# A change to a kernel

A Trainium2 kernel in Tile. Each change is traced through the code before it is run; then its result is given, and at the end why.

## The inputs

From the reference program:

~~~python
D_MODEL = 1024
BATCH = 1
SEQ = 256
DEPTH = 2
HEAD_DIM = 64
N_MIXERS = 4
GROUP_WIDTH = D_MODEL // N_MIXERS
N_GROUP_HEADS = GROUP_WIDTH // HEAD_DIM
DIFF_HALF = HEAD_DIM // 2
ROPE_THETA = 10000.0
MAX_POS_OFFSET = 4096
Q_BLOCK = 128
MOBA_BLOCK = 256
MOBA_TOPK = 3
MOBA_Q_BLOCK = 32
NSA_CMP_LEN = 32
NSA_CMP_STRIDE = 16
NSA_CMP_HIDDEN = 256
NSA_SEL_BLOCK = 64
NSA_SEL_TOPK = 16
NSA_WINDOW = 512
NSA_N_BRANCH = 3
D_FF = 3584
N_EXPERTS = 8
TOP_K = 2
MOE_ROW_BLOCK = 256
PLE_DIM = 256
LN_EPS = 1e-5
RMS_EPS = 1e-5
DEEPNORM_ALPHA = (2 * DEPTH) ** 0.25
DEEPNORM_BETA = (8 * DEPTH) ** -0.25
IN_SPLITS = (GROUP_WIDTH,) * 10 + (HEAD_DIM,) * 6 + (N_GROUP_HEADS * NSA_N_BRANCH,)
N_IN = sum(IN_SPLITS)
kernel_name = 'hymba_style_sb_diff_moba_nsa_deepnorm_moe'
_drawn_inputs = setup_inputs
def setup_inputs(seed: int = 0) -> dict:
    key = jax.random.key(seed)
    ks = jax.random.split(key, 24)
    f32 = jnp.float32
    n_dense = (DEPTH + 1) // 2
    n_moe = DEPTH // 2
    def nrm(k, shape, scale):
        return jax.random.normal(k, shape, f32) * scale
    offsets = jax.random.randint(ks[2], (BATCH, 1), 0, MAX_POS_OFFSET, dtype=jnp.int32)
    return {
        'x': nrm(ks[0], (BATCH, SEQ, D_MODEL), 1.0),
        'p': nrm(ks[1], (DEPTH, BATCH, SEQ, PLE_DIM), 1.0),
        'positions': offsets + jnp.arange(SEQ, dtype=jnp.int32)[None, :],
        'w_in': nrm(ks[3], (DEPTH, D_MODEL, N_IN), D_MODEL ** -0.5),
        'w_out': nrm(ks[4], (DEPTH, D_MODEL, D_MODEL), D_MODEL ** -0.5 * DEEPNORM_BETA),
        'ln_mix_g': 1.0 + nrm(ks[5], (DEPTH, D_MODEL), 0.02),
        'ln_mix_b': nrm(ks[6], (DEPTH, D_MODEL), 0.02),
        'diff_lambda': nrm(ks[7], (DEPTH, 4, DIFF_HALF), 0.1),
        'diff_gain': 1.0 + nrm(ks[8], (DEPTH, HEAD_DIM), 0.02),
        'nsa_cmp_pos': nrm(ks[9], (DEPTH, 2, NSA_CMP_LEN, HEAD_DIM), 0.1),
        'nsa_cmp_w1': nrm(ks[10], (DEPTH, 2, NSA_CMP_LEN * HEAD_DIM, NSA_CMP_HIDDEN), (NSA_CMP_LEN * HEAD_DIM) ** -0.5),
        'nsa_cmp_w2': nrm(ks[11], (DEPTH, 2, NSA_CMP_HIDDEN, HEAD_DIM), NSA_CMP_HIDDEN ** -0.5),
        'ffn_w1': nrm(ks[12], (n_dense, D_MODEL, D_FF), D_MODEL ** -0.5),
        'ffn_w3': nrm(ks[13], (n_dense, D_MODEL, D_FF), D_MODEL ** -0.5),
        'ffn_w2': nrm(ks[14], (n_dense, D_FF, D_MODEL), D_FF ** -0.5 * DEEPNORM_BETA),
        'moe_router': nrm(ks[15], (n_moe, D_MODEL, N_EXPERTS), D_MODEL ** -0.5),
        'moe_w1': nrm(ks[16], (n_moe, N_EXPERTS, D_MODEL, D_FF), D_MODEL ** -0.5),
        'moe_w3': nrm(ks[17], (n_moe, N_EXPERTS, D_MODEL, D_FF), D_MODEL ** -0.5),
        'moe_w2': nrm(ks[18], (n_moe, N_EXPERTS, D_FF, D_MODEL), D_FF ** -0.5 * DEEPNORM_BETA),
        'ln_ffn_g': 1.0 + nrm(ks[19], (DEPTH, D_MODEL), 0.02),
        'ln_ffn_b': nrm(ks[20], (DEPTH, D_MODEL), 0.02),
        'ple_proj': nrm(ks[21], (DEPTH, PLE_DIM, D_MODEL), PLE_DIM ** -0.5),
        'ple_gate': nrm(ks[22], (DEPTH, D_MODEL, D_MODEL), D_MODEL ** -0.5),
    }
def setup_inputs(seed=0):
    import zlib
    import numpy as np
    out = dict(_drawn_inputs(seed))
    spreads = {}
    factors = {'diff_lambda': 3.629, 'diff_gain': 8.0, 'nsa_cmp_pos': 8.0}
    for name, (base, spread) in spreads.items():
        noise = np.random.default_rng([zlib.crc32(name.encode()), seed]).standard_normal(out[name].shape)
        drawn = base * np.exp(spread * noise) if base else spread * noise
        out[name] = __import__('jax').numpy.asarray(drawn.astype(out[name].dtype))
    for name, factor in factors.items():
        out[name] = (out[name] * factor).astype(out[name].dtype)
    return out
~~~

## The kernel

This version passes the check below. Parts that the changes do not touch are left out, as marked.

~~~python
import math
from contextlib import ExitStack
import numpy as np
import concourse.bass as bass
import concourse.tile as tile
from concourse import mybir
FT = mybir.dt.float32
FR = mybir.dt.float32r
BF = mybir.dt.bfloat16
I32 = mybir.dt.int32
U32 = mybir.dt.uint32
AF = mybir.ActivationFunctionType
OP = mybir.AluOpType
AX = mybir.AxisListType
S, D, DEPTH = 256, 1024, 2
NT = S // 128
KD = D // 128
N_IN = 2956
D_FF, N_EXP = 3584, 8
NFC = D_FF // 512
PLE = 256
ALPHA = (2 * DEPTH) ** 0.25
EPS = 1e-5
NEG = -1e30
NCMP = 15
PI = math.pi
MAGIC = 1.5 * 2.0 ** 23
RAW_BUFS = 4
EXTRA_RAW = 4
# ... lines 30 to 36 stand in the diff
        body(ctx, tc, nc, I, out)
def body(ctx, tc, nc, I, out):
    consts = ctx.enter_context(tc.tile_pool(name="consts", bufs=1))
    pers = ctx.enter_context(tc.tile_pool(name="pers", bufs=1))
    wpool = ctx.enter_context(tc.tile_pool(name="wpool", bufs=1))
    tmp_ctx = ExitStack()
    tmpc = tmp_ctx.enter_context(tc.tile_pool(name="tmpc", bufs=1, reuse_waits="tile"))
    psum = ctx.enter_context(tc.tile_pool(name="psum", bufs=1, space=bass.MemoryType.PSUM))
    def ps_tile(shape, tag, bufs):
        return psum.tile(shape, FT, tag=tag, name=tag, bufs=bufs)
    def acc():
        return ps_tile([128, 512], "acc", 4)
    def work():
        return ps_tile([128, 512], "wk", 4)
# ... lines 51 to 54 left out
            t = extra[0].tile([128, CHUNK], FT, tag="rawx", name="rawx", bufs=EXTRA_RAW)
# ... lines 56 to 71 left out
    def weights(src, shape):
        m = UNIT // shape[2]
        r = min(m * (CHUNK // (m * shape[2])), shape[1])
        for c in range(0, shape[1], r):
            raw = load_raw(src[:, c:c + r], [128, r, shape[2]])
            for u in range(0, r, m):
                wh, wl = split_unit(raw[:, u:u + m])
# ... lines 79 to 84 left out
    def split_sb(hi, lo, src):
        nc.scalar.activation(hi, src, AF.Copy)
        nc.vector.tensor_sub(lo, src, hi.bitcast(FT))
    def mm3(ps, xh, xl, wh, wl, first, last):
        nc.tensor.matmul(ps, xh, wh, start=first, stop=False)
        nc.tensor.matmul(ps, xl, wh, start=False, stop=False)
        nc.tensor.matmul(ps, xh, wl, start=False, stop=last)
    h = pers.tile([128, NT, D], FT, name="h")
    for t in range(NT):
        nc.sync.dma_start(h[:, t], I["x"][0, t * 128:(t + 1) * 128])
    rel = tmpc.tile([128, 128], I32, name="rel")
    nc.gpsimd.iota(rel, pattern=[[1, 128]], base=0, channel_multiplier=-1)
    ident = consts.tile([128, 128], FT, name="ident")
# ... lines 98 to 109 stand in the diff
    nc.vector.memset(negones, -1.0)
    before = consts.tile([128, 128], BF, name="before")
    nc.vector.tensor_scalar(before, rel, 0.0, None, op0=OP.is_gt)
    ones_b = consts.tile([128, 128], BF, name="ones_b")
    nc.vector.memset(ones_b, 1.0)
    shift = consts.tile([128, 2, 256], FT, name="shift")
    nc.vector.memset(shift, 0.0)
    nc.vector.tensor_scalar(shift[:, 0, :128], rel, -1.0, None, op0=OP.is_equal)
    sh1 = tmpc.tile([128, 256], I32, name="sh1")
    nc.gpsimd.iota(sh1, pattern=[[1, 256]], base=-127, channel_multiplier=-1)
    nc.vector.tensor_scalar(shift[:, 1], sh1, 0.0, None, op0=OP.is_equal)
    ciot = tmpc.tile([128, NT, 4, NCMP], I32, name="ciot")
    nc.gpsimd.iota(ciot, pattern=[[-128, NT], [0, 4], [16, NCMP]], base=31, channel_multiplier=-1)
# ... lines 123 to 129 stand in the diff
    one_c = consts.tile([128, 1], FT, name="one_c")
    nc.vector.memset(one_c, 1.0)
    fold = consts.tile([80, NCMP], FT, name="fold")
    fj = tmpc.tile([80, NCMP], FT, name="fj")
    nc.vector.tensor_scalar(fj, rel[:80, :NCMP], -64.0, None, op0=OP.is_equal)
    nc.vector.tensor_add(fold, fj, ident[:80, :NCMP])
    pos_i = tmpc.tile([128, NT], I32, name="pos_i")
# ... lines 137 to 157 left out
    sinB = consts.tile([128, NT, 2, 16], FT, name="sinB")
    cosC = consts.tile([128, NT, 2, 32], FT, name="cosC")
    sinC = consts.tile([128, NT, 2, 32], FT, name="sinC")
    for cs, sn, a, b in ((cosB, sinB, 0, 16), (cosC, sinC, 16, 48)):
        n = b - a
        for j in range(2):
            nc.scalar.activation(cs[:, :, j], absr[:, :, a:b], AF.Sin, bias=halfpi, scale=-1.0)
# ... lines 165 to 177 stand in the diff
    nc.tensor.transpose(pe_ps[:, :64], posenc, ident[:64, :64])
    posT = consts.tile([128, DEPTH, 2, 16], FT, name="posT")
    nc.vector.tensor_copy(posT, pe_ps[:, :64].rearrange("p (i c l) -> p i c l", i=DEPTH, c=2))
    dl = tmpc.tile([128, DEPTH, 4, 32], FT, name="dl")
    nc.sync.dma_start(dl.rearrange("p i a b -> p (i a b)"),
                      I["diff_lambda"].rearrange("i a b -> (i a b)").unsqueeze(0).to_broadcast([128, 256]))
    dg = tmpc.tile([128, DEPTH, 64], FT, name="dg")
# ... lines 185 to 189 left out
    nc.vector.tensor_reduce(lams, lamp, axis=AX.X, op=OP.add)
# ... lines 191 to 199 left out
    def turn_tile(src, n, hi, lo, t):
        ts = slice(t * 128, (t + 1) * 128)
        for k in range(0, n, 4):
            m = min(4, n - k)
            p = work().rearrange("p (a b) -> p a b", a=4)[:, :m]
            for j in range(m):
                nc.tensor.transpose(p[:, j], src[:, t, (k + j) * 128:(k + j + 1) * 128], ident)
            split_sb(hi[:, k:k + m, ts], lo[:, k:k + m, ts], p)
    def turned(n, tag, pool):
        return [pool.tile([128, n, S], FR, name=tag + c, tag=tag + c) for c in "hl"]
    def x_split(src, n, tag, pool=pers):
# ... lines 211 to 214 left out
    def linear(ps, xT, src, shape, between=None):
        parts = list(weights(src, shape))
        K = len(parts)
        for t in range(NT):
            if t and between is not None:
                between()
            ts = slice(t * 128, (t + 1) * 128)
            for k, (wh, wl) in enumerate(parts):
                for f, p in enumerate(ps[t]):
                    fs = slice(f * 512, f * 512 + p.shape[1])
                    mm3(p, xT[0][:, k, ts], xT[1][:, k, ts], wh[:, fs], wl[:, fs],
                        k == 0, k == K - 1)
    def ple_pre(i, pool):
        pp = pool.tile([128, NT, D], FT, name="pp")
        pt = pool.tile([128, NT, PLE], FT, name="pt", tag="pt")
        nc.sync.dma_start(pt, I["p"][i, 0].rearrange("(t p) d -> p t d", p=128))
        ph, pl = x_split(pt, PLE // 128, "pT", pool)
        ps = [[acc() for _ in range(2)] for _ in range(NT)]
        src = I["ple_proj"][i].rearrange("(k p) n -> p k n", p=128)
        for k, (wh, wl) in enumerate(weights(src, [128, 2, D])):
            for t in range(NT):
                ts = slice(t * 128, (t + 1) * 128)
                for f in range(2):
                    fs = slice(f * 512, (f + 1) * 512)
                    mm3(ps[t][f], ph[:, k, ts], pl[:, k, ts], wh[:, fs], wl[:, fs], k == 0, k == 1)
        for t in range(NT):
            for f in range(2):
                nc.scalar.activation(pp[:, t, f * 512:(f + 1) * 512], ps[t][f], AF.Copy)
        return pp
    def load_gb(g, b, pool):
        gb = pool.tile([128, 2, D], FT, name="gb", tag="gb", bufs=1)
        nc.sync.dma_start(gb[:, 0], g.unsqueeze(0).to_broadcast([128, D]))
        nc.sync.dma_start(gb[:, 1], b.unsqueeze(0).to_broadcast([128, D]))
        return gb
    def rsqrt(y, x, pool):
        n = x.shape[1]
        u = pool.tile([128, n], I32, name="nwu", tag="nwu", bufs=2)
        w = pool.tile([128, n], FT, name="nww", tag="nww", bufs=2)
        nc.vector.tensor_scalar(u, x.bitcast(I32), 1, None, op0=OP.logical_shift_right)
        nc.vector.tensor_scalar(y.bitcast(I32), u, -1.0, float(0x5F3759DF), op0=OP.mult, op1=OP.add)
        for _ in range(3):
# ... lines 256 to 297 stand in the diff
            ps = [acc() for _ in range(NT)]
            linear([[p] for p in ps], hT, I["ple_gate"][i].rearrange("(k p) n -> p k n", p=128)[:, :, fs],
                   [128, KD, 512])
            for t in range(NT):
                sg = pool.tile([128, 512], FT, name="sg", tag="sg", bufs=1)
                nc.scalar.activation(sg, ps[t], AF.Sigmoid)
                nc.vector.tensor_mul(sg, sg, pp[:, t, fs])
                nc.vector.tensor_add(h[:, t, fs], h[:, t, fs], sg)
    def mixer(i, hT):
        tab = tc.keep_in_program_order(nc.scalar.preload_act_table_set("natural_log_exp_and_others"))
        with tc.tile_pool(name=f"attn{i}", bufs=1, reuse_waits="tile") as ap, tc.issue_after(tab.ins):
            return mixer_body(i, hT, ap)
    def mixer_body(i, hT, ap):
        hh, hl = hT
# ... lines 312 to 320 left out
        def rope(dst, src, cs, sn, H, hd):
            half = hd // 2
            sh = [128, NT, H, hd]
            for t in range(NT):
                tmp = ap.tile([128, 512], FT, name="rtmp", tag="rtmp")
                tv = tmp[:, :H * hd].rearrange("p (h d) -> p h d", h=H)
                c = cs[:, t].rearrange("p j f -> p (j f)").unsqueeze(1).to_broadcast([128, H, hd])
                nc.vector.tensor_mul(dst[:, t], src[:, t], c)
                for j in range(2):
                    s = sn[:, t, j].unsqueeze(1).to_broadcast([128, H, half])
                    nc.vector.tensor_mul(tv[:, :, j * half:(j + 1) * half],
                                         src[:, t, :, (1 - j) * half:(2 - j) * half], s)
# ... lines 333 to 339 stand in the diff
            for t in range(NT):
# ... lines 341 to 347 stand in the diff
                    rs = slice(j * r, (j + 1) * r)
                    if j % 2:
                        nc.scalar.activation(pad[rs, :, j, ts], p[rs, 2:4], AF.Copy)
                    else:
                        nc.vector.tensor_copy(pad[rs, :, j, ts], p[rs, 2:4])
            return qT
        def scores(qT, kb):
            P0 = ap.tile([128, 4, 128], FT, name="P0", tag="P0", bufs=2)
            P1 = ap.tile([128, 4, 256], FT, name="P1", tag="P1", bufs=2)
# ... lines 357 to 363 stand in the diff
                                 start=False, stop=True, skip_group_check=True)
            nc.vector.tensor_reduce(mx[:, 0], s0, axis=AX.X, op=OP.max, negate=True)
            for a in range(4):
                nc.scalar.activation(P0[:, a], s0[:, a], AF.Exp, bias=mx[:, 0, a:a + 1],
# ... lines 368 to 377 stand in the diff
                    nc.scalar.activation(P1[:, n], s1[:, a], AF.Exp, bias=mx[:, 1, n:n + 1],
                                         accum_out=den[:, 1, n:n + 1])
            nc.vector.reciprocal(den, den)
            return P0, P1, den
        def p_transpose(P0, P1):
            PT = ap.tile([128, 3, 4, 128], FT, name="PT", tag="PT", bufs=2)
            for n, (src, off) in enumerate(((P0, 0), (P1, 0), (P1, 128))):
# ... lines 385 to 400 left out
        def bc(x):
            return x.unsqueeze(3).to_broadcast([128, NT, 4, 64])
        mh, ml = {}, {}
        def finish(g, o):
            mh[g] = ap.tile([128, 2, S], FR, name="mh", tag="mh", bufs=4)
            ml[g] = ap.tile([128, 2, S], FR, name="ml", tag="ml", bufs=4)
            for t in range(NT):
# ... lines 408 to 420 stand in the diff
                              I["nsa_cmp_w2"][i].rearrange("c (a p) d -> p (c a) d", p=128))
        pjk = project(2560, 2956)
        gat = ap.tile([128, NT, 4, 3], FT, name="gat", tag="gat")
        gv = gat.rearrange("p t a g -> p t (a g)")
# ... lines 425 to 448 stand in the diff
            nc.vector.tensor_mul(den, den, gat[:, :, :, 1 + br])
            PT = p_transpose(P0, P1)
            o = pv(PT, lambda t, a: pjk[:, t, vc0:vc0 + 64])
            if br == 0:
                nc.vector.tensor_mul(mo, o, bc(den))
            else:
                tmp = ap.tile([128, NT, 4, 64], FT, name="otmp", tag="rtmp")
# ... lines 456 to 486 stand in the diff
        hexp = ap.tile([128, 2, 2, NCMP], FT, name="hexp", tag="hexp")
        nc.scalar.activation(hexp, hid, AF.Exp, scale=-1.0)
        nc.vector.tensor_scalar(hexp, hexp, 1.0, None, op0=OP.add)
        nc.vector.reciprocal(hexp, hexp)
        hsil = ap.tile([128, 2, 2, NCMP], FT, name="hsil", tag="hsil")
        nc.vector.tensor_mul(hsil, hexp, hid)
        kvp = work()
# ... lines 494 to 500 left out
        for j in range(2):
            rs = slice(64 * j, 64 * j + 64)
# ... lines 503 to 506 left out
        sc = scp[:, :NT * 4 * NCMP].rearrange("p (t a n) -> p t a n", t=NT, a=4)
        nc.tensor.matmul(scp[:, :NT * 4 * NCMP], ident_b, mask_c.rearrange("p t a n -> p (t a n)"),
                         start=True, stop=False, skip_group_check=True)
        for t in range(NT):
            for b in range(2):
                nc.tensor.matmul(sc[:, t, 2 * b:2 * b + 2], dqT[:, b, t * 128:(t + 1) * 128], kcmp,
                                 start=False, stop=True, skip_group_check=True)
# ... lines 514 to 520 stand in the diff
        nc.scalar.activation(pcv, pcv, AF.Exp)
        cd = ap.tile([128, NT, 4], FT, name="cd", tag="cd")
        nc.vector.tensor_reduce(cd, pcv, axis=AX.X, op=OP.add)
        nc.vector.tensor_scalar(cd, cd, 1e-30, None, op0=OP.max)
        nc.vector.reciprocal(cd, cd)
        nc.vector.tensor_mul(cd, cd, gat[:, :, :, 0])
        pcp = work().rearrange("p (t a b) -> p t a b", t=NT, a=2)
# ... lines 528 to 544 left out
        qT = qk_transpose(rf[:, :, :256], rf[:, :, 256:], 0.125, pad2)
# ... lines 546 to 548 left out
        mo = out_tile()
# ... lines 550 to 558 left out
        qT = qk_transpose(rf[:, :, :256], rf[:, :, 256:], 32.0 ** -0.5, pad4)
# ... lines 560 to 569 left out
        mo = out_tile()
        sq = ap.tile([128, NT, 4, 64], FT, name="otmp", tag="rtmp")
        nc.scalar.activation(sq, o, AF.Square)
        ms = ap.tile([128, NT, 4], FT, name="ms", tag="ms")
        nc.vector.tensor_reduce(ms, sq, axis=AX.X, op=OP.add)
# ... lines 575 to 577 left out
        nc.vector.tensor_mul(mo, o, bc(mr))
        nc.vector.tensor_mul(mo, mo, gains[:, i][:, None, None, :].to_broadcast([128, NT, 4, 64]))
        finish(1, mo)
        pj = project(0, 512)
        kT = qk_transpose(pj[:, :, 256:], pj[:, :, :256], 0.125, pad2)
        zs = []
# ... lines 584 to 597 stand in the diff
                             start=False, stop=True, skip_group_check=True)
        zs.append(z)
        sp = ap.tile([128, 3, 512], FT, name="sp", tag="PT", bufs=2)
        for b in range(3):
            nc.scalar.activation(sp[:, b], zs[b], AF.Abs)
            nc.scalar.activation(sp[:, b], sp[:, b], AF.Exp, scale=-1.0)
            nc.scalar.activation(sp[:, b], sp[:, b], AF.Ln, bias=one_c)
# ... lines 605 to 607 left out
        for b in (2, 0, 1):
            nc.tensor.matmul(zs[b], negtri, sp[:, b], start=False, stop=True, skip_group_check=True)
            if b < 2:
                zv = zs[b].rearrange("p (a b) -> p a b", a=2)
                nc.tensor.matmul(zv[:, :, 128:], negones, sp1[:, 2 * b:2 * b + 2], start=False, stop=True,
                                 skip_group_check=True)
# ... lines 614 to 619 left out
            nc.tensor.matmul(o[:, 0, a], w0[:, a, :128], va0, start=True, stop=True)
            nc.tensor.matmul(o[:, 1, a], w0[:, a, 128:], va0, start=True, stop=False)
            nc.tensor.matmul(o[:, 1, a], w1[:, a], va1, start=False, stop=True)
# ... lines 623 to 628 stand in the diff
        for g in (3, 2):
            for k, (wh, wl) in enumerate(weights(wo[:, 2 * g:2 * g + 2], [128, 2, D])):
                for t in range(NT):
                    ts = slice(t * 128, (t + 1) * 128)
                    for f in range(2):
                        fs = slice(f * 512, (f + 1) * 512)
# ... lines 635 to 638 left out
        for t in range(NT):
            ts = slice(t * 128, (t + 1) * 128)
            for g in (1, 0):
                for k, (wh, wl) in enumerate(parts[g]):
                    for f in range(2):
                        fs = slice(f * 512, (f + 1) * 512)
# ... lines 645 to 647 left out
    def swiglu_dense(hT, w1d, w3d, w2d):
        hh, hl = hT
        with tc.tile_pool(name="ffn", bufs=1, reuse_waits="tile") as fp:
# ... lines 651 to 681 left out
            for c in range(NFC + 1):
# ... lines 683 to 690 left out
                    down(gT, c - 1)
                if c < NFC:
                    ps = up(w3d, c)
# ... lines 694 to 747 stand in the diff
            cnt = mp.tile([128, 1], FT, name="cnt")
            nc.vector.tensor_reduce(cnt, ps, axis=AX.X, op=OP.max)
# ... lines 750 to 756 stand in the diff
                oh = mp.tile([128, NT, 128], FR, name="oh", tag="oh", bufs=1)
                for t in range(NT):
                    nc.vector.tensor_scalar(oh[:, t], slots[:, base:base + 128], slot[:, t, e:e + 1], None,
                                            op0=OP.is_equal)
                xs = mp.tile([128, D], FT, name="xs", tag="xs", bufs=1)
                for f in range(2):
                    fs = slice(f * 512, (f + 1) * 512)
# ... lines 764 to 786 left out
            def up(wd, c, xT, between=None):
                ps = work()
                src = wd.rearrange("(k p) n -> p k n", p=128)[:, :, c * 512:(c + 1) * 512]
# ... lines 790 to 794 left out
            def put_back(y, ohT):
                for f in range(2):
                    fs = slice(f * 512, (f + 1) * 512)
                    yh = mp.tile([128, 512], FR, name="yh", tag="yh", bufs=1)
                    yl = mp.tile([128, 512], FR, name="yl", tag="yl", bufs=1)
                    split_sb(yh, yl, y[f])
                    for t in range(NT):
# ... lines 802 to 808 stand in the diff
                p = work().rearrange("p (a b) -> p a b", a=4)
                for j in range(4):
# ... lines 811 to 818 stand in the diff
                def turn_last():
                    nonlocal gT
                    if g is not None:
                        gT = turn(g)
                for n in range(len(steps) + 1):
                    if n:
                        pe, pc = steps[n - 1]
# ... lines 826 to 834 left out
                    if n:
                        for j, (wh, wl) in enumerate(weights_down(I["moe_w2"][0, pe], pc)):
                            for f in range(2):
                                fs = slice(f * 512, (f + 1) * 512)
                                mm3(y[pe][f], gT[0][:, j], gT[1][:, j], wh[:, fs], wl[:, fs],
                                    pc == 0 and j == 0, pc == NFC - 1 and j == 3)
                    if n < len(steps):
# ... lines 842 to 844 left out
                        if c == 3 and e + 1 < N_EXP:
                            got[e + 1] = gather(e + 1, base)
                    if n and pc == NFC - 1:
                        put_back(y[pe], got[pe][2])
            experts(0)
# ... lines 850 to 859 stand in the diff
        ps = mixer(i, hT)
# ... lines 861 to 875 stand in the diff
            hT = x_split(h, KD, "hT")
    nc.sync.dma_start(out[0].rearrange("(t p) d -> p t d", p=128), h)
_INS = ["x", "p", "positions", "w_in", "w_out", "ln_mix_g", "ln_mix_b", "diff_lambda", "diff_gain",
        "nsa_cmp_pos", "nsa_cmp_w1", "nsa_cmp_w2", "ffn_w1", "ffn_w3", "ffn_w2", "moe_router",
        "moe_w1", "moe_w3", "moe_w2", "ln_ffn_g", "ln_ffn_b", "ple_proj", "ple_gate"]
# ... lines 881 to 897 left out
~~~

## The check

Each version is built for the chip and then run in the instruction-level simulator with its race detector on. The run must end, and the outputs must be finite and agree with the reference within bounds. A version can fail by a data race, a semaphore race, a deadlock, NaN or inf, wrong values, a read of memory that it has not written, or a refusal by the build. The simulator fills memory that was never written with NaN and refuses most reads of bytes that still belong to an earlier tile. Tile gives a tile its slot at its first write; tiles of one tag take their slots in the order in which the code first writes them, while other ready work may be reordered; a deadlock over slots is found when the kernel is built.

## Change 1, to the kernel above

~~~diff
--- before.py
+++ after.py
@@ -30,7 +30,27 @@
 SPLIT_BUFS = 5
 UNIT = 1024
 CHUNK = 2048
+import collections as _c
+REC=_c.OrderedDict()
+class _P:
+    def __init__(s,p,name): s.p=p; s.n=name
+    def tile(s,shape,dt,**k):
+        import numpy as _n
+        b=int(_n.prod(shape[1:]))*(2 if dt==BF else 4)
+        key=(s.n,k.get('tag') or k.get('name'))
+        v=max(b,REC.get(key,(0,0))[0]); REC[key]=(v,max(k.get('bufs') or 1,REC.get(key,(0,0))[1]))
+        return s.p.tile(shape,dt,**k)
+class _TC:
+    def __init__(s,tc): s.__dict__['tc']=tc
+    def __getattr__(s,a): return getattr(s.tc,a)
+    def tile_pool(s,name=None,**k):
+        import contextlib
+        @contextlib.contextmanager
+        def f():
+            with s.tc.tile_pool(name=name,**k) as p: yield _P(p,name)
+        return f()
 def build(tc, I, out):
+    tc=_TC(tc)
     nc = tc.nc
     ctx = ExitStack()
     with ctx:
@@ -98,12 +118,10 @@
     nc.vector.tensor_scalar(ident, rel, 0.0, None, op0=OP.is_equal)
     ident_b = consts.tile([128, 128], BF, name="ident_b")
     nc.vector.tensor_scalar(ident_b, rel, 0.0, None, op0=OP.is_equal)
-    mask_q = consts.tile([128, 256], BF, name="mask_q")
-    nc.vector.memset(mask_q[:, :128], 0.0)
-    nc.vector.tensor_scalar(mask_q[:, 128:], rel, 0.0, NEG, op0=OP.is_gt, op1=OP.mult)
-    mask_k = consts.tile([128, 256], BF, name="mask_k")
-    nc.vector.tensor_scalar(mask_k[:, :128], rel, 0.0, NEG, op0=OP.is_le, op1=OP.mult)
-    nc.vector.memset(mask_k[:, 128:], 0.0)
+    mask_q = consts.tile([128, 128], BF, name="mask_q")
+    nc.vector.tensor_scalar(mask_q, rel, 0.0, NEG, op0=OP.is_gt, op1=OP.mult)
+    mask_k = consts.tile([128, 128], BF, name="mask_k")
+    nc.vector.tensor_scalar(mask_k, rel, 0.0, NEG, op0=OP.is_le, op1=OP.mult)
     negtri = consts.tile([128, 128], FT, name="negtri")
     nc.vector.tensor_scalar(negtri, rel, 0.0, -1.0, op0=OP.is_le, op1=OP.mult)
     negones = consts.tile([128, 128], FT, name="negones")
@@ -123,7 +141,7 @@
     mask_c = consts.tile([128, NT, 4, NCMP], BF, name="mask_c")
     nc.vector.tensor_scalar(mask_c, ciot, 0.0, NEG, op0=OP.is_gt, op1=OP.mult)
     slots = consts.tile([128, 256], FT, name="slots")
-    nc.gpsimd.iota(slots, pattern=[[1, 256]], base=0, channel_multiplier=0,
+    nc.gpsimd.iota(slots, pattern=[[1, 256]], base=1, channel_multiplier=0,
                    allow_small_or_imprecise_dtypes=True)
     halfpi = consts.tile([128, 1], FT, name="halfpi")
     nc.vector.memset(halfpi, PI / 2)
@@ -165,13 +183,6 @@
             nc.scalar.activation(sn[:, :, j], ang[:, :, a:b], AF.Sin, scale=2.0 * j - 1.0)
     epsc = consts.tile([128, 1], FT, name="epsc")
     nc.vector.memset(epsc, EPS)
-    lnp = tmpc.tile([64, 128], FT, name="lnp")
-    for j, name in enumerate(("ln_mix_g", "ln_mix_b", "ln_ffn_g", "ln_ffn_b")):
-        nc.sync.dma_start(lnp[16 * j:16 * j + 16], I[name].rearrange("i (k p) -> (i k) p", p=128))
-    ln_ps = work()
-    nc.tensor.transpose(ln_ps[:, :64], lnp, ident[:64, :64])
-    lnT = consts.tile([128, 4, DEPTH, KD], FT, name="lnT")
-    nc.vector.tensor_copy(lnT, ln_ps[:, :64].rearrange("p (j i k) -> p j i k", j=4, i=DEPTH))
     posenc = tmpc.tile([64, 128], FT, name="posenc")
     nc.sync.dma_start(posenc, I["nsa_cmp_pos"].rearrange("i c (l2 two) d -> (i c l2) (two d)", two=2))
     pe_ps = work()
@@ -256,42 +267,26 @@
             nc.vector.tensor_mul(w, y, y)
             nc.vector.scalar_tensor_tensor(w, w, -0.5, x, op0=OP.mult, op1=OP.mult)
             nc.vector.scalar_tensor_tensor(y, w, 1.5, y, op0=OP.add, op1=OP.mult)
-    def layer_norm(t, j, i, gb, hT, ps, pool):
-        sm = pers.tile([128, 2], FT, name="lnsm", tag="lnsm", bufs=2)
-        nm = pers.tile([128, 1], FT, name="lnnm", tag="lnnm", bufs=2)
-        if ps is None:
-            nc.vector.tensor_reduce(sm, h[:, t].rearrange("p (f d) -> p f d", f=2), axis=AX.X, op=OP.add)
-        else:
+    def table(name):
+        return tc.keep_in_program_order(nc.scalar.preload_act_table_set(name))
+    def layer_norm(t, gb, ps, sm, z, pool):
+        if ps is not None:
             for f in range(2):
                 fs = slice(f * 512, (f + 1) * 512)
                 nc.vector.scalar_tensor_tensor(h[:, t, fs], h[:, t, fs], ALPHA, ps[f], op0=OP.mult, op1=OP.add,
-                                               accum_out=sm[:, f:f + 1])
-        nc.vector.tensor_scalar(nm, sm[:, 0:1], sm[:, 1:2], -1.0 / D, op0=OP.add, op1=OP.mult)
-        sq = pool.tile([128, D], BF, name="lnsq", tag="lnsq", bufs=1)
+                                               accum_out=sm[:, t, f:f + 1])
+        nm = pers.tile([128, 1], FT, name="lnnm", tag="lnnm", bufs=2)
+        nc.vector.tensor_scalar(nm, sm[:, t, 0:1], sm[:, t, 1:2], -1.0 / D, op0=OP.add, op1=OP.mult)
+        sq = pool.tile([128, D], BF, name="lnsq", tag="sg", bufs=1)
         ss = pers.tile([128, 1], FT, name="lnss", tag="lnss", bufs=2)
         nc.scalar.activation(sq, h[:, t], AF.Square, bias=nm, accum_out=ss)
+        nc.vector.scalar_tensor_tensor(z[:, t], h[:, t], nm, gb[:, 0], op0=OP.add, op1=OP.mult)
         nc.scalar.activation(ss, ss, AF.Sqrt, bias=epsc, scale=1.0 / D)
         rs = pers.tile([128, 1], FT, name="lnrs", tag="lnrs", bufs=2)
         nc.vector.reciprocal(rs, ss)
-        ts = slice(t * 128, (t + 1) * 128)
         for f in range(2):
             fs = slice(f * 512, (f + 1) * 512)
-            nc.vector.tensor_scalar(h[:, t, fs], h[:, t, fs], nm, rs, op0=OP.add, op1=OP.mult)
-            p = work().rearrange("p (a b) -> p a b", a=4)
-            for a in range(4):
-                k = 4 * f + a
-                nc.tensor.transpose(p[:, a], h[:, t, k * 128:(k + 1) * 128], ident)
-            v = pool.tile([128, 4, 128], FT, name="lnv", tag="lnv", bufs=1)
-            for a in range(4):
-                k = 4 * f + a
-                g1, b1 = lnT[:, j, i, k:k + 1], lnT[:, j + 1, i, k:k + 1]
-                if a % 2:
-                    nc.scalar.activation(v[:, a], p[:, a], AF.Identity, bias=b1, scale=g1)
-                else:
-                    nc.vector.tensor_scalar(v[:, a], p[:, a], g1, b1, op0=OP.mult, op1=OP.add)
-            split_sb(hT[0][:, 4 * f:4 * f + 4, ts], hT[1][:, 4 * f:4 * f + 4, ts], v)
-        nc.gpsimd.tensor_mul(h[:, t], h[:, t], gb[:, 0])
-        nc.gpsimd.tensor_add(h[:, t], h[:, t], gb[:, 1])
+            nc.vector.scalar_tensor_tensor(h[:, t, fs], z[:, t, fs], rs, gb[:, 1, fs], op0=OP.mult, op1=OP.add)
     def ple(i, hT, pp, pool):
         for f in range(2):
             fs = slice(f * 512, (f + 1) * 512)
@@ -333,7 +328,7 @@
                 nc.vector.tensor_add(dst[:, t], dst[:, t], tv)
         def hv(x, H):
             return x.rearrange("p t (h d) -> p t h d", h=H)
-        def qk_transpose(q, k, scale, pad):
+        def qk_transpose(q, k, scale, pad, kpart=None):
             m = pad.shape[2]
             r = 128 // m
             qT = ap.tile([128, 2, S], FT, name="qT", tag="qT", bufs=2)
@@ -341,7 +336,7 @@
                 p = work().rearrange("p (a b) -> p a b", a=4)
                 for j in range(2):
                     nc.tensor.transpose(p[:, j], q[:, t, j * 128:(j + 1) * 128], ident)
-                    nc.tensor.transpose(p[:, 2 + j], k[:, t, j * 128:(j + 1) * 128], ident)
+                    nc.tensor.transpose(p[:, 2 + j], kpart(t, j) if kpart else k[:, t, j * 128:(j + 1) * 128], ident)
                 ts = slice(t * 128, (t + 1) * 128)
                 nc.scalar.activation(qT[:, :, ts], p[:, 0:2], AF.Copy, scale=scale)
                 for j in range(m):
@@ -357,7 +352,7 @@
             mx = ap.tile([128, NT, 4], FT, name="mx", tag="mx", bufs=2)
             den = ap.tile([128, NT, 4], FT, name="den", tag="den", bufs=2)
             s0 = work().rearrange("p (a b) -> p a b", a=4)
-            nc.tensor.matmul(s0, ident_b, mask_q[:, None, 128:].to_broadcast([128, 4, 128]),
+            nc.tensor.matmul(s0, ident_b, mask_q[:, None, :].to_broadcast([128, 4, 128]),
                              start=True, stop=False, skip_group_check=True)
             for b in range(2):
                 nc.tensor.matmul(s0[:, 2 * b:2 * b + 2], qT[:, b, 0:128], kb(b)[:, :, 0:128],
@@ -368,10 +363,10 @@
                                      accum_out=den[:, 0, a:a + 1])
             for b in range(2):
                 s1 = work().rearrange("p (a b) -> p a b", a=2)
-                nc.tensor.matmul(s1, ident_b, mask_q[:, None, :].to_broadcast([128, 2, 256]),
-                                 start=True, stop=False, skip_group_check=True)
-                nc.tensor.matmul(s1, qT[:, b, 128:256], kb(b), start=False, stop=True,
+                nc.tensor.matmul(s1, qT[:, b, 128:256], kb(b), start=True, stop=False,
                                  skip_group_check=True)
+                nc.tensor.matmul(s1[:, :, 128:], ident_b, mask_q[:, None, :].to_broadcast([128, 2, 128]),
+                                 start=False, stop=True, skip_group_check=True)
                 nc.vector.tensor_reduce(mx[:, 1, 2 * b:2 * b + 2], s1, axis=AX.X, op=OP.max, negate=True)
                 for a in range(2):
                     n = 2 * b + a
@@ -408,13 +403,18 @@
                 turn_tile(o.rearrange("p t a d -> p t (a d)"), 2, mh[g], ml[g], t)
         def out_tile():
             return ap.tile([128, NT, 4, 64], FT, name="mo", tag="mo", bufs=1)
+        Gs = ap.tile([128, 2, 16, 80], FR, name="Gs", tag="Gs")
+        nc.gpsimd.memset(Gs.bitcast(FT), 0.0)
+        kr = ap.tile([128, NT, 2, 64], FT, name="kr", tag="kr")
+        cmpT = [ap.tile([128, S], FT, name="cmpT", tag="cmpT", bufs=2) for c in range(2)]
+        G = [ap.tile([128, 16, NCMP], FT, name="G", tag="G", bufs=2) for _ in range(2)]
+        qr = ap.tile([128, NT, 4, 64], FT, name="qr", tag="ro1", bufs=1)
+        dqT = ap.tile([128, 2, S], FT, name="dqT", tag="dqT")
+        kcmp = ap.tile([128, 2, NCMP], FT, name="kcmp", tag="kcmp")
+        pad4 = ap.tile([128, 2, 4, S], FT, name="pad4", tag="pad4")
         pad2 = ap.tile([128, 2, 2, S], FT, name="pad2", tag="pad2")
-        pad4 = ap.tile([128, 2, 4, S], FT, name="pad4", tag="pad4")
-        kcmp = ap.tile([128, 2, NCMP], FT, name="kcmp", tag="kcmp")
-        Gs = ap.tile([128, 16, 80], FR, name="Gs", tag="Gs")
         for x in (kcmp, pad2, pad4):
             nc.gpsimd.memset(x, 0.0)
-        nc.gpsimd.memset(Gs.bitcast(FT), 0.0)
         cw2 = ap.tile([128, 2, 2, 2, 64], FT, name="cw2", tag="cw2")
         for j in range(2):
             nc.sync.dma_start(cw2[:, :, :, j].rearrange("p c a d -> p (c a) d"),
@@ -425,24 +425,35 @@
         nc.scalar.activation(gv, pjk[:, :, 384:396], AF.Exp, scale=-1.0)
         nc.vector.tensor_scalar(gv, gv, 1.0, None, op0=OP.add)
         nc.vector.reciprocal(gv, gv)
-        kk = ap.tile([128, NT, 4, 64], FT, name="kk", tag="kk")
-        kr = ap.tile([128, NT, 2, 64], FT, name="kr", tag="kr")
         for j, c0 in enumerate((128, 256)):
             rope(kr[:, :, j:j + 1], pjk[:, :, c0:c0 + 64].unsqueeze(2), cosC, sinC, 1, 64)
-            nc.vector.tensor_copy(kk[:, :, 2 * j:2 * j + 2], kr[:, :, j:j + 1].to_broadcast([128, NT, 2, 64]))
+        for c in range(2):
+            p = work()
+            for t in range(NT):
+                ksl = pjk[:, t, c * 64:(c + 1) * 64]
+                nc.tensor.transpose(p[:64, t * 128:(t + 1) * 128], ksl, ident)
+            nc.vector.tensor_copy(cmpT[c][:64], p[:64, :256])
+            p2 = work()
+            for t in range(NT):
+                ksl = pjk[:, t, c * 64:(c + 1) * 64]
+                nc.tensor.matmul(p2[64:128, :256], ksl, shift[:, t], start=t == 0, stop=t == NT - 1)
+            nc.vector.tensor_copy(cmpT[c][64:128], p2[64:128, :256])
+        for c in range(2):
+            src = bass.AP(tensor=cmpT[c].tensor, offset=cmpT[c].offset,
+                          ap=[list(cmpT[c].ap[0]), [2, 16], [16, NCMP]])
+            nc.vector.tensor_add(G[c], src, posT[:, i, c].unsqueeze(2).to_broadcast([128, 16, NCMP]))
+            split_sb(Gs[:, c, :, :NCMP], Gs[:, c, :, 64:64 + NCMP], G[c])
         pjq = project(2048, 2560)
         vq = pjq[:, :, 0:256]
         dq = pjq[:, :, 256:512]
-        qr = ap.tile([128, NT, 4, 64], FT, name="qr", tag="ro1", bufs=1)
         rope(qr, hv(dq, 4), cosC, sinC, 4, 64)
-        dqT = ap.tile([128, 2, S], FT, name="dqT", tag="dqT")
         p = work().rearrange("p (a t b) -> p a t b", a=2, t=NT)
         for t in range(NT):
             for j in range(2):
                 nc.tensor.transpose(p[:, j, t], dq[:, t, j * 128:(j + 1) * 128], ident)
         nc.scalar.activation(dqT, p.rearrange("p a t b -> p a (t b)"), AF.Copy, scale=0.125)
-        qTD = qk_transpose(qr.rearrange("p t a d -> p t (a d)"), kk.rearrange("p t a d -> p t (a d)"),
-                           0.125, pad2)
+        qTD = qk_transpose(qr.rearrange("p t a d -> p t (a d)"), None, 0.125, pad2,
+                           lambda t, j: kr[:, t, j:j + 1].to_broadcast([128, 2, 64]))
         mo = out_tile()
         for br, vc0 in ((0, 192), (1, 320)):
             P0, P1, den = scores(qTD, lambda b: pad2[:, br])
@@ -456,31 +467,14 @@
                 nc.vector.tensor_mul(tmp, o, bc(den))
                 nc.vector.tensor_add(mo, mo, tmp)
         pj = project(1536, 2048)
-        cmpT = [ap.tile([128, S], FT, name=f"cmpT{c}", tag=f"cmpT{c}") for c in range(2)]
-        for c in range(2):
-            p = work()
-            for t in range(NT):
-                ksl = pjk[:, t, c * 64:(c + 1) * 64]
-                nc.tensor.transpose(p[:64, t * 128:(t + 1) * 128], ksl, ident)
-            nc.vector.tensor_copy(cmpT[c][:64], p[:64, :256])
-            p2 = work()
-            for t in range(NT):
-                ksl = pjk[:, t, c * 64:(c + 1) * 64]
-                nc.tensor.matmul(p2[64:128, :256], ksl, shift[:, t], start=t == 0, stop=t == NT - 1)
-            nc.vector.tensor_copy(cmpT[c][64:128], p2[64:128, :256])
         hid = work()[:, :2 * 2 * NCMP].rearrange("p (c a n) -> p c a n", c=2, a=2)
         for c in range(2):
-            g = ap.tile([128, 16, NCMP], FT, name="G", tag="G", bufs=2)
-            src = bass.AP(tensor=cmpT[c].tensor, offset=cmpT[c].offset,
-                          ap=[list(cmpT[c].ap[0]), [2, 16], [16, NCMP]])
-            nc.vector.tensor_add(g, src, posT[:, i, c].unsqueeze(2).to_broadcast([128, 16, NCMP]))
-            split_sb(Gs[:, :, :NCMP], Gs[:, :, 64:64 + NCMP], g)
             hp = work()[:, :256]
             src = I["nsa_cmp_w1"][i, c].rearrange("(l p) n -> p l n", p=128)
             for l, (wh, wl) in enumerate(weights(src, [128, 16, 256])):
-                nc.tensor.matmul(hp[:80], Gs[:, l], wh, start=l == 0, stop=False)
-                nc.tensor.matmul(hp[:80], Gs[:, l], wl, start=False, stop=l == 15)
-            hsb = ap.tile([80, 256], FT, name="hsb", tag="hsb")
+                nc.tensor.matmul(hp[:80], Gs[:, c, l], wh, start=l == 0, stop=False)
+                nc.tensor.matmul(hp[:80], Gs[:, c, l], wl, start=False, stop=l == 15)
+            hsb = ap.tile([80, 256], FT, name="hsb", tag="cmpT", bufs=2)
             nc.scalar.activation(hsb, hp[:80], AF.Copy)
             for a in range(2):
                 nc.tensor.matmul(hid[:, c, a], hsb[:, a * 128:(a + 1) * 128], fold, start=True, stop=True)
@@ -514,7 +508,7 @@
         cm = ap.tile([128, NT, 4], FT, name="cm", tag="cm")
         nc.vector.tensor_reduce(cm, sc, axis=AX.X, op=OP.max)
         nc.vector.tensor_scalar(cm, cm, NEG / 10, None, op0=OP.max)
-        pc = ap.tile([128, NT, 4, 32], FT, name="pc", tag="pc")
+        pc = ap.tile([128, NT, 4, 32], FT, name="pc", tag="G", bufs=2)
         nc.gpsimd.memset(pc, 0.0)
         pcv = pc[:, :, :, :NCMP]
         nc.vector.tensor_sub(pcv, sc, cm.unsqueeze(3).to_broadcast([128, NT, 4, NCMP]))
@@ -584,14 +578,14 @@
         for b in range(2):
             z = work()
             zv = z.rearrange("p (a b) -> p a b", a=2)
-            nc.tensor.matmul(zv, ident_b, mask_k[:, None, :].to_broadcast([128, 2, 256]),
-                             start=True, stop=False, skip_group_check=True)
-            nc.tensor.matmul(zv, kT[:, b, :128], pad2[:, b], start=False, stop=True,
+            nc.tensor.matmul(zv, kT[:, b, :128], pad2[:, b], start=True, stop=False,
                              skip_group_check=True)
+            nc.tensor.matmul(zv[:, :, :128], ident_b, mask_k[:, None, :].to_broadcast([128, 2, 128]),
+                             start=False, stop=True, skip_group_check=True)
             zs.append(z)
         z = work()
         zv = z.rearrange("p (a b) -> p a b", a=4)
-        nc.tensor.matmul(zv, ident_b, mask_k[:, None, :128].to_broadcast([128, 4, 128]),
+        nc.tensor.matmul(zv, ident_b, mask_k[:, None, :].to_broadcast([128, 4, 128]),
                          start=True, stop=False, skip_group_check=True)
         for b in range(2):
             nc.tensor.matmul(zv[:, 2 * b:2 * b + 2], kT[:, b, 128:], pad2[:, b, :, 128:],
@@ -623,6 +617,7 @@
         mo = out_tile()
         nc.vector.tensor_copy(mo, o)
         finish(0, mo)
+        table("sqrt_and_others")
         wo = I["w_out"][i].rearrange("(k p) n -> p k n", p=128)
         ps = [[acc() for _ in range(2)] for _ in range(NT)]
         n = 0
@@ -694,54 +689,59 @@
                     for t in range(NT):
                         nc.vector.tensor_mul(sl[:, t], sl[:, t], ps[t])
             return y
-    def swiglu_moe(hT):
+    def swiglu_moe(hT, meanwhile):
         hh, hl = hT
         with tc.tile_pool(name="moe", bufs=1, reuse_waits="tile") as mp:
             hsh = mp.tile([128, NT, D], FR, name="hsh")
             hsl = mp.tile([128, NT, D], FR, name="hsl")
-            split_sb(hsh, hsl, h)
             rw = mp.tile([128, KD, N_EXP], FT, name="rw")
             nc.sync.dma_start(rw, I["moe_router"][0].rearrange("(k p) e -> p k e", p=128))
             rwh = mp.tile([128, KD, N_EXP], FR, name="rwh")
             rwl = mp.tile([128, KD, N_EXP], FR, name="rwl")
             split_sb(rwh, rwl, rw)
+            sums = pers.tile([128, NT, 2], FT, name="sums", tag="lnsm", bufs=2)
+            table("exp_and_others")
+            lgT = mp.tile([N_EXP, S], FT, name="lgT")
+            for t in range(NT):
+                ts = slice(t * 128, (t + 1) * 128)
+                ps = work()[:N_EXP, :128]
+                for k in range(KD):
+                    mm3(ps, rwh[:, k], rwl[:, k], hh[:, k, ts], hl[:, k, ts], k == 0, k == KD - 1)
+                nc.scalar.activation(lgT[:, ts], ps, AF.Copy)
+            ps = work()[:, :NT * N_EXP].rearrange("p (t e) -> p t e", t=NT)
+            for t in range(NT):
+                nc.tensor.transpose(ps[:, t], lgT[:, t * 128:(t + 1) * 128], ident[:N_EXP, :N_EXP])
+            lg = mp.tile([128, NT, N_EXP], FT, name="lg")
+            nc.vector.tensor_copy(lg, ps)
+            m8 = mp.tile([128, NT, 8], FT, name="m8")
+            i8 = mp.tile([128, NT, 8], U32, name="i8")
+            for t in range(NT):
+                nc.vector.max(m8[:, t], lg[:, t])
+                nc.vector.max_index(i8[:, t], m8[:, t], lg[:, t])
+            fi = mp.tile([128, NT, 2], FT, name="fi")
+            nc.vector.tensor_scalar(fi, i8[:, :, 0:2], 1.0, None, op0=OP.add)
+            oh = mp.tile([128, NT, 2, N_EXP], FT, name="ohe")
+            nc.vector.tensor_tensor(oh, slots[:, None, None, :N_EXP].to_broadcast([128, NT, 2, N_EXP]),
+                                    fi.unsqueeze(3).to_broadcast([128, NT, 2, N_EXP]), op=OP.is_equal)
             sel = mp.tile([128, NT, N_EXP], BF, name="sel")
+            nc.vector.tensor_add(sel, oh[:, :, 0], oh[:, :, 1])
+            ps = work()[:, :NT * N_EXP].rearrange("p (t e) -> p t e", t=NT)
+            for t in range(NT):
+                for u in range(t):
+                    nc.tensor.matmul(ps[:, t], ones_b, sel[:, u], start=u == 0, stop=False)
+                nc.tensor.matmul(ps[:, t], before, sel[:, t], start=t == 0, stop=True)
+            slot = mp.tile([128, NT, N_EXP], FT, name="slot")
+            nc.vector.scalar_tensor_tensor(slot, ps, 1.0, sel, op0=OP.add, op1=OP.mult)
+            g2 = mp.tile([128, NT, 2], FT, name="g2")
+            nc.vector.tensor_sub(g2[:, :, 1], m8[:, :, 1], m8[:, :, 0])
+            nc.scalar.activation(g2[:, :, 1], g2[:, :, 1], AF.Exp)
+            table("silu_and_others")
+            nc.vector.tensor_scalar(g2[:, :, 0], g2[:, :, 1], 1.0, None, op0=OP.add)
+            nc.vector.reciprocal(g2[:, :, 0], g2[:, :, 0])
+            nc.vector.tensor_mul(g2[:, :, 1], g2[:, :, 1], g2[:, :, 0])
+            nc.vector.tensor_mul(oh, oh, g2.unsqueeze(3).to_broadcast([128, NT, 2, N_EXP]))
             gate = mp.tile([128, NT, N_EXP], FT, name="gate")
-            slot = mp.tile([128, NT, N_EXP], FT, name="slot")
-            for t in range(NT):
-                ts = slice(t * 128, (t + 1) * 128)
-                ps = work()[:, :N_EXP]
-                for k in range(KD):
-                    mm3(ps, hh[:, k, ts], hl[:, k, ts], rwh[:, k], rwl[:, k], k == 0, k == KD - 1)
-                lg = mp.tile([128, N_EXP], FT, name="lg", tag="lg", bufs=2)
-                nc.vector.tensor_copy(lg, ps)
-                m8 = mp.tile([128, 8], FT, name="m8", tag="m8", bufs=2)
-                i8 = mp.tile([128, 8], U32, name="i8", tag="i8", bufs=2)
-                nc.vector.max(m8, lg)
-                nc.vector.max_index(i8, m8, lg)
-                fi = mp.tile([128, 2], FT, name="fi", tag="fi", bufs=2)
-                nc.vector.tensor_copy(fi, i8[:, 0:2])
-                g2 = mp.tile([128, 2], FT, name="g2", tag="g2", bufs=2)
-                nc.vector.tensor_sub(g2[:, 1:2], m8[:, 1:2], m8[:, 0:1])
-                nc.scalar.activation(g2[:, 1:2], g2[:, 1:2], AF.Exp)
-                nc.vector.tensor_scalar(g2[:, 0:1], g2[:, 1:2], 1.0, None, op0=OP.add)
-                nc.vector.reciprocal(g2[:, 0:1], g2[:, 0:1])
-                nc.vector.tensor_mul(g2[:, 1:2], g2[:, 1:2], g2[:, 0:1])
-                oh = mp.tile([128, 2, N_EXP], FT, name="ohe", tag="ohe", bufs=2)
-                for j in range(2):
-                    nc.vector.tensor_scalar(oh[:, j], slots[:, :N_EXP], fi[:, j:j + 1], None, op0=OP.is_equal)
-                nc.vector.tensor_add(sel[:, t], oh[:, 0], oh[:, 1])
-                nc.vector.tensor_scalar(gate[:, t], oh[:, 0], g2[:, 0:1], None, op0=OP.mult)
-                nc.vector.scalar_tensor_tensor(gate[:, t], oh[:, 1], g2[:, 1:2], gate[:, t],
-                                               op0=OP.mult, op1=OP.add)
-            for t in range(NT):
-                ps = work()[:, :N_EXP]
-                for u in range(t):
-                    nc.tensor.matmul(ps, ones_b, sel[:, u], start=u == 0, stop=False)
-                nc.tensor.matmul(ps, before, sel[:, t], start=t == 0, stop=True)
-                s1 = mp.tile([128, N_EXP], FT, name="s1", tag="s1", bufs=2)
-                nc.vector.scalar_tensor_tensor(s1, ps, 1.0, sel[:, t], op0=OP.add, op1=OP.mult)
-                nc.vector.tensor_scalar(slot[:, t], s1, 1.0, None, op0=OP.subtract)
+            nc.vector.tensor_add(gate, oh[:, :, 0], oh[:, :, 1])
             ps = work()[:, :N_EXP]
             for t in range(NT):
                 nc.tensor.matmul(ps, ones_b, sel[:, t], start=t == 0, stop=t == NT - 1)
@@ -750,7 +750,7 @@
             over = mp.tile([128, 1], I32, name="over")
             nc.vector.tensor_scalar(over, cnt, 128.0, None, op0=OP.is_gt)
             for t in range(NT):
-                nc.vector.tensor_scalar(h[:, t], h[:, t], ALPHA, None, op0=OP.mult)
+                split_sb(hsh[:, t], hsl[:, t], h[:, t])
             xg_h = pers.tile([128, KD, 256], FR, name="xgh", tag="hTh")
             xg_l = pers.tile([128, KD, 256], FR, name="xgl", tag="hTl")
             def gather(e, base):
@@ -802,7 +802,8 @@
                         p = work()
                         nc.tensor.matmul(p, ohT[:, t], yh, start=True, stop=False)
                         nc.tensor.matmul(p, ohT[:, t], yl, start=False, stop=True)
-                        nc.vector.tensor_add(h[:, t, fs], h[:, t, fs], p)
+                        nc.vector.scalar_tensor_tensor(h[:, t, fs], h[:, t, fs], 1.0, p, op0=OP.mult, op1=OP.add,
+                                                       accum_out=sums[:, t, f:f + 1])
             def turn(g):
                 gh = mp.tile([128, 4, 128], FR, name="gh", tag="gh", bufs=2)
                 gl = mp.tile([128, 4, 128], FR, name="gl", tag="gl", bufs=2)
@@ -811,8 +812,13 @@
                     nc.tensor.transpose(p[:, j], g[:, 256 * (j // 2) + j % 2:256 * (j // 2 + 1):2], ident)
                 split_sb(gh, gl, p)
                 return gh, gl
+            extras = []
             def experts(base):
                 got = {0: gather(0, base)}
+                if base == 0:
+                    for t in range(NT):
+                        nc.vector.tensor_scalar(h[:, t], h[:, t], ALPHA, None, op0=OP.mult)
+                    extras.append(meanwhile())
                 y = {}
                 steps = [(e, c) for e in range(N_EXP) for c in range(NFC)]
                 g = gT = None
@@ -850,10 +856,15 @@
             flag = nc.values_load(over[0:1, 0:1], min_val=0, max_val=1)
             with tc.If(flag > 0):
                 experts(128)
-    def norm_turn(ps, j, i, gb, pool):
+            return sums, extras[0]
+    def norm_turn(ps, gb, sm, pool):
         hT = turned(KD, "hT", pers)
+        if sm is None:
+            sm = pers.tile([128, NT, 2], FT, name="lnsm", tag="lnsm", bufs=2)
+        z = pool.tile([128, CHUNK], FT, tag="rawx", name="lnz", bufs=EXTRA_RAW).rearrange("p (t d) -> p t d", t=NT)
         for t in range(NT):
-            layer_norm(t, j, i, gb, hT, None if ps is None else ps[t], pool)
+            layer_norm(t, gb, None if ps is None else ps[t], sm, z, pool)
+            turn_tile(h, KD, *hT, t)
         return hT
     hT = x_split(h, KD, "hT")
     for i in range(DEPTH):
@@ -861,15 +872,17 @@
         with tc.tile_pool(name=f"post{i}", bufs=1, reuse_waits="tile") as pool:
             extra[0] = pool
             gb = load_gb(I["ln_mix_g"][i], I["ln_mix_b"][i], pool)
-            hT = norm_turn(ps, 0, i, gb, pool)
-            pp = ple_pre(i, pool)
+            hT = norm_turn(ps, gb, None, pool)
             gb = load_gb(I["ln_ffn_g"][i], I["ln_ffn_b"][i], pool)
             if i % 2 == 0:
+                pp = ple_pre(i, pool)
                 ps = swiglu_dense(hT, I["ffn_w1"][i // 2], I["ffn_w3"][i // 2], I["ffn_w2"][i // 2])
+                sm = None
             else:
-                swiglu_moe(hT)
+                sm, pp = swiglu_moe(hT, lambda: ple_pre(i, pool))
                 ps = None
-            hT = norm_turn(ps, 2, i, gb, pool)
+            table("sqrt_and_others")
+            hT = norm_turn(ps, gb, sm, pool)
             ple(i, hT, pp, pool)
             extra[0] = None
         if i + 1 < DEPTH:
~~~

### Trace

1. The hunks in the diff's order.
   - `REC`, `_P`, `_TC`: a recorder around pools, and `tc=_TC(tc)` in `build`.
   - `mask_q`, `mask_k`: 256 columns become 128. `slots` starts at 1. `lnp`/`lnT` go.
   - `layer_norm`: new body with `z`, and `lnsq` under tag `sg`. `table` is new.
   - `qk_transpose` gains `kpart`.
   - `scores` and the `z` loop: product first, mask added to half the bank.
   - `mixer_body`: `Gs` doubles, `cmpT`/`G` move up, `hsb` takes tag `cmpT`, `pc` takes tag `G`, `kk` goes.
   - `swiglu_moe`: router in transposed form, batched over t, `meanwhile`, and `sums` filled by `put_back`.
   - `norm_turn` takes `z` from tag `rawx`.

2. Does the recorder alter a tile? `_P.tile` forwards `shape`, `dt` and `**k`. Every printed call names its tile, and printed pools are used through `.tile` alone. `tc.If`, `tc.issue_after` and `tc.keep_in_program_order` reach the real object through `__getattr__`. `f()` is a context manager, so `ctx.enter_context` takes it. Instructions are unchanged.

3. Masks. `rel[p,j] = j - p`. Old `mask_q[:, :128]` was zero, and so was `mask_k[:, 128:]`. In `s1`, queries 128..255 meet keys 0..255, so only keys 128.. need masking: `s1[:, :, 128:]`, 2×128 columns. In `zv` keys 0..127 meet all queries, so only `zv[:, :, :128]` needs it. The halves match.

4. Written bits in those banks. The first matmul, `start=True`, writes all 2×256 = 512 fp32 columns, one 2 KiB bank. It clears the bank's bits and sets them for every column, as the Trainium skill's PSUM page has it. The mask matmul, `start=False`, finds its 256 columns set and adds. -1e30 plus a score stays near -1e30, so exp gives 0. Matmuls complete in program order on TensorE.

5. Columns 0..127 of `s1` never see `stop=True` before `reduce`. Does that matter? The same skill page measures `last_mm` as having no effect, and both calls carry `skip_group_check=True`. Later `negtri` and `negones` matmuls add onto set bits, as intended.

6. Compression moved. For c=0: `p[:64]` is copied to `cmpT[0][:64]`, and `p2[64:128]` to the other half. `src` reaches 2·15+16·14 = 254 < 256. `G[0]` and then `Gs[:, 0]` are written; c=1 goes to `Gs[:, 1]`. Columns 15..63 and 79 of the 80 come from `memset(Gs.bitcast(FT), 0.0)`, coded first, so no NaN enters `hp[:80]`. The matmul reads `Gs[:, c, l]`, 80 columns, under the same index.

7. Slots there. Tag `cmpT`, 2 bufs, in write order: cmpT0, cmpT1, hsb(c=0), hsb(c=1). `hsb` needs cmpT0 released, whose last reader is the add into `G[0]`, long before. Tag `G`: G0, G1, `pc`; G0 ends at `split_sb`. `pc` is 2·4·32·4 = 1024 bytes against 960 for G. `qr` in `ro1` is called earlier, but its first write is still the rope after `pjq`, so its slot order is unmoved. No cycle forms.

8. Space in attn: `Gs` goes from 5120 to 10240 bytes. `kk` returns 2048, `hsb` and `pc` about 2 KiB, the consts 768. Net growth is small; the total cannot be formed from the printed lines.

9. `kpart(t, j)` gives `kr[:, t, j:j+1].to_broadcast([128, 2, 64])`: partition step untouched, free steps 0 and 1, 128 elements. `kk` held `kr_j` in heads 2j and 2j+1, so columns j·128.. were that pair and the values agree. Is a repeated source legal to TensorE? An operand is a start and step/count pairs, and later dims are element steps, so a zero step is expressible. The builder's shape check in `transpose` is not shown; this stays a risk.

10. LayerNorm. `z = (h + nm) * g`, then `h = z * rs + b`, then `turn_tile(h, KD, *hT, t)`. Old `hT` was the same value via `lnT`. `Square` reads `h[:, t]` before the overwrite; Tile tracks that. `lnsq` is 1024·2 = 2048 bytes, equal to `sg` at 512·4. `z` is 2048 fp32 = NT·D.

11. Could `z` jam `rawx` (4 bufs)? At the second norm, earlier `rawx` tiles are the first norm's `z` and weights, all read by code written before this `z`. Later ones, for `ple_gate`, wait behind `z`, which frees after two norm passes. Nothing that `z` needs stands behind it.

12. Router. `mm3(ps, rwh[:, k], rwl[:, k], hh[:, k, ts], ...)` yields [8,128], transposed through `ident[:8,:8]` into [128,8] per t: the same three products. `fi = i8 + 1` meets `slots[..:8]` = 1..8. The broadcasts have three free dims as written, [0,2][0,2][1,8] against [2,2][1,2][0,8].

13. Prefix counts share a bank. t=0: `before`, start and stop. t=1: `ones_b` with start clears bits only, then `before` adds on its own columns; t=0's data stays. `slot = (count+1)*sel` is 1-based, with 0 for unselected. `slots[:, base:base+128]` holds base+1..base+128, so 0 matches nothing. Second pass: 129..256.

14. `h` scaling moved into `experts(0)` after `gather(0)`. The split to `hsh` is coded earlier and reads unscaled `h`; `put_back` comes after scaling. The rest of gather is left out. `base == 0` keeps the second pass from rescaling.

15. `sums`: each `put_back` call writes `sums[:, t, f]` from the whole new row half. Does it overwrite or accumulate? The old norm wrote `accum_out` into an unset `sm`, so it overwrites. The last call, in either pass, leaves the final sum. All four cells are written before `nm` reads them.

16. `meanwhile()` takes four `acc` tiles and drains them into `pp` before any `y` writes in code order. It does not touch `hTh`/`hTl`. New tags in `post1` while `moe` is open resemble `pers` tags opened late.

17. Table loads: `keep_in_program_order` around the preload is the form `mixer` uses. Whether the builder knows `"silu_and_others"` is not shown; the Trainium skill does not list that name.

18. Weighing. No printed line yields a wrong value, an unordered access or an unwritten read. The riskiest new access is the half-bank mask onto a full-bank product, closed by `start=True` over all 512 columns. What remains is refusal by the build: the broadcast transpose operand, the set name, or space. The forecast is a pass.

Verdict before the run: it passes the check (chance of passing: 76 in 100).

### Result

The version was refused by the build.

~~~text
AssertionError: matmul: the stationary operand (lhsT) lowers to [[256, 128], [0, 2], [1, 64]], which must be a [K, M] pattern with exactly one free dimension (got 3 dims including the partition dim); slice or rearrange lhsT so its free dims merge (the compiler back end: "RHS AP can only have one free dimension")
  line 871, in body: ps = mixer(i, hT)
  line 304, in mixer: return mixer_body(i, hT, ap)
  line 455, in mixer_body: qTD = qk_transpose(qr.rearrange("p t a d -> p t (a d)"), None, 0.125, pad2,
  line 339, in qk_transpose: nc.tensor.transpose(p[:, 2 + j], kpart(t, j) if kpart else k[:, t, j * 128:(j + 1) * 128], ident)
~~~

## Trying a fix

The build refuses the `k` transpose in `qk_transpose`: its input is the stationary operand and may have one free dimension. For `kr`, a row is NT·2·64 = 256 elements, so `kr[:, t, j:j+1].to_broadcast([128, 2, 64])` lowers to [256, 128], [0, 2], [1, 64]. The steps 0 and 1 cannot merge. Step 9 allowed the zero step and left the shape check open. The `kpart` lambda, put in for `kk`, set this off. A repair must supply 128 contiguous columns holding `kr_j` twice. A `kk` written after `rope(qr, ...)` can borrow tag `rtmp`, whose 512 fp32 are exactly its 2·4·64, so the space which the change freed stays free. Written before that rope, it would block the rope's own `rtmp` tiles. No other printed stationary operand repeats a dimension.

~~~diff
--- before.py
+++ after.py
@@ -453,6 +453,9 @@
                 nc.tensor.transpose(p[:, j, t], dq[:, t, j * 128:(j + 1) * 128], ident)
         nc.scalar.activation(dqT, p.rearrange("p a t b -> p a (t b)"), AF.Copy, scale=0.125)
+        kk = ap.tile([128, NT, 4, 64], FT, name="kk", tag="rtmp")
+        for j in range(2):
+            nc.vector.tensor_copy(kk[:, :, 2 * j:2 * j + 2], kr[:, :, j:j + 1].to_broadcast([128, NT, 2, 64]))
         qTD = qk_transpose(qr.rearrange("p t a d -> p t (a d)"), None, 0.125, pad2,
-                           lambda t, j: kr[:, t, j:j + 1].to_broadcast([128, 2, 64]))
+                           lambda t, j: kk[:, t, 2 * j:2 * j + 2].rearrange("p a d -> p (a d)"))
         mo = out_tile()
         for br, vc0 in ((0, 192), (1, 320)):
~~~

Heads 2j and 2j+1 of `kk` are adjacent, so the operand merges to one run of 128 columns with the old values. In `rtmp`, `kk` follows the last rope tile and its transposes finish before `otmp` is written in branch 1, so no slot cycle forms and no space is added. What remains is what the refusal hid: the total in SBUF, the name `silu_and_others`, and the rebuilt router. A pass is likelier than not. Chance of passing: 72 in 100.

The patched version passed the check.

The run confirms the merged operand and that `rtmp`'s order closes without a deadlock; the patched version was not run on a chip. The patch cures the fault for the check and gives up the saved `kk` copies, which now wait for the rope's `rtmp` tiles. "A repair must supply 128 contiguous columns" is too strong: two products of 64 columns each, into `p[:64]` and `p[64:128]`, are another place to mend, untried.

## Why change 1 failed

The deciding rule comes from the message: the stationary operand of a matmul must have exactly one free dimension. The Trainium skill's TensorE page shows why a transpose falls under it: a matmul computes `lhsT.T @ rhs`, and a transpose `in.T @ identity`. Before the change, VectorE took the broadcast in the copy into `kk`, and the transpose read a contiguous slice.

On a chip. The build refuses this version, so no program exists and nothing reaches a chip.

The trace in hindsight. Step 9 went wrong. It found the right free steps, then said: "An operand is a start and step/count pairs, and later dims are element steps, so a zero step is expressible." That describes operands in general; it does not show that the stationary operand of a matmul accepts two free dims. The step left this as a risk, and step 18 listed it first among possible refusals but still forecast a pass.

The printed code offered a warning. The broadcast operands it hands to matmul, such as `mask_q[:, None, :].to_broadcast(...)`, stand in the moving position. The printed transpose inputs, such as `src[:, t, (k + j) * 128:(k + j + 1) * 128]` and the stride-2 slice of `g`, have one free dim. The removed `kk` copy made such an input.

The other risks that step 18 named, the set name and the space, did not come true: the patched version keeps both the name and the new tiles, and it passed.

To carry over. When a change removes a staging copy and feeds a broadcast view straight to a TensorE transpose or as `lhsT`, write out its lowered step/count pairs and check that the free dims merge into one; a legal moving operand says nothing about the stationary one.
